# A change to a kernel

A Trainium2 kernel in raw Bass. Each change is traced through the code before it is run; then its result is given, and at the end why.

## The inputs

From the reference program:

~~~python
D_MODEL = 1024
BATCH = 1
SEQ = 512
DEPTH = 2
GRID_W = 64
NA_HEADS = 8
NA_HEAD_DIM = 64
NA_WIN_ROWS = 8
NA_WIN_COLS = 16
NA_W = NA_HEADS * NA_HEAD_DIM
RET_HEADS = 4
RET_QK_DIM = 128
RET_V_DIM = 256
RET_CHUNK = 128
RET_QK_W = RET_HEADS * RET_QK_DIM
RET_V_W = RET_HEADS * RET_V_DIM
ROPE_BASE = 10000.0
IN_SIZES = (NA_W, NA_W, NA_W, RET_QK_W, RET_QK_W, RET_V_W, RET_V_W, D_MODEL, D_MODEL)
IN_SPLITS = tuple(int(s) for s in np.cumsum(IN_SIZES)[:-1])
D_IN = int(sum(IN_SIZES))
D_FF = 2816
CONV_W = 3
PLE_DIM = 256
LN_EPS = 1e-5
GN_EPS = 1e-6
DEEPNORM_ALPHA = (2.0 * DEPTH) ** 0.25
DEEPNORM_BETA = (8.0 * DEPTH) ** -0.25
DEPTH_2 = 1
D_MIX = D_MODEL
D_POOL = D_MIX // 2
D_SSM = D_MIX - D_POOL
POOL_WINDOWS = (2, 4, 8, 16)
N_POOL_GROUPS = len(POOL_WINDOWS)
POOL_GROUP = D_POOL // N_POOL_GROUPS
SSM_GROUP = 16
N_SSM_GROUPS = D_SSM // SSM_GROUP
SSM_STATE = 64
D_FF_2 = -(-8 * D_MODEL // (3 * 256)) * 256
RMS_EPS = 1e-6
DT_MIN = 1e-3
DT_MAX = 1e-1
def setup_inputs(seed=0):
    out = dict(first_inputs(seed))
    for name, value in second_inputs(seed + 1).items():
        if name != "x":
            out[name + "_2"] = value
    return out
def setup_inputs(seed=0):
    import zlib
    import numpy as np
    out = dict(_drawn_inputs(seed))
    spreads = {}
    factors = {'na_rpb': 48.0,
     'ret_decay_b': 21.408,
     'w_branch_a': 5.518,
     'conv_b': 8.0,
     'norm_mix_2': 6.115,
     'pool_scale_2': 6.814,
     'lam_re_2': 64.0,
     'lam_im_2': 42.6,
     'log_dt_2': 43.52,
     'b_re_2': 60.344,
     'b_im_2': 60.392,
     'c_re_2': 59.288,
     'c_im_2': 59.08,
     'b_glu_2': 200.0,
     'norm_ffn_2': 16.581,
     'norm_final_2': 22.443,
     'ret_decay_f': 23.848,
     'ln1_b': 8.0,
     'ln2_b': 8.0}
    for name, (base, spread) in spreads.items():
        noise = np.random.default_rng([zlib.crc32(name.encode()), seed]).standard_normal(out[name].shape)
        drawn = base * np.exp(spread * noise) if base else spread * noise
        out[name] = __import__('jax').numpy.asarray(drawn.astype(out[name].dtype))
    for name, factor in factors.items():
        out[name] = (out[name] * factor).astype(out[name].dtype)
    return out
~~~

## The kernel

This version passes the check below. Parts that the changes do not touch are left out, as marked.

~~~python
import concourse.bass as bass
from concourse import mybir
from contextlib import ExitStack
F32 = mybir.dt.float32
F32R = mybir.dt.float32r
ALU = mybir.AluOpType
ACT = mybir.ActivationFunctionType
P = 128
T = 512
D = 1024
KT = D // P
DEPTH = 2
GRID_W, ROWS, WIN_ROWS, WIN_COLS = 64, 8, 8, 16
# ... lines 14 to 16 left out
KEYS = 4 * HC * ROWS
RET_H, RET_DK, RET_DV = 4, 128, 256
FF = 2816
FT = FF // P
PLE_T = 2
ALPHA = (2.0 * DEPTH) ** 0.25
# ... lines 23 to 28 stand in the diff
OUT0 = BR0 + BR_U
PLE0 = OUT0 + OUT_U
UP0 = PLE0 + PLE_U
DOWN0 = UP0 + UP_U
# ... lines 33 to 60 left out
NORM_C, POOLS_C, SKIP_C, BGLU_C, HALF_C, QUART_C, INV_C = 0, 24, 28, 32, 36, 38, 42
# ... lines 62 to 73 left out
OUT_ORDER, OUT_EARLY = (0, 1, 6, 7, 2, 3, 4, 5), 6
# ... lines 75 to 80 left out
def build(nc, a, out):
    ctx = ExitStack()
    with ctx:
        at = [nc.sbuf_base]
        def place(name, shape, dt=F32, offset=None):
            size = 4
            for s in shape[1:]:
                size *= s
            if offset is None:
                offset, at[0] = at[0], at[0] + (size + 31) // 32 * 32
            return nc.alloc_sbuf_tensor_at(name, shape, dt, offset=offset)
# ... lines 92 to 100 stand in the diff
        z = place("z", [P, KT, T])
        ident = place("ident", [P, P])
        mean_w = place("mean_w", [P, P])
        pick = place("pick", [P, 4, P])
# ... lines 105 to 109 left out
        decay = place("decay", [P, 2, DEPTH * RET_H])
        decay_a = place("decay_a", [P, 2 * DEPTH * RET_H])
        decay_b = place("decay_b", [P, 2 * DEPTH * RET_H])
        at[0] = (at[0] + 127) // 128 * 128
        c_at = at[0]
        rope = place("rope", [P, 2, T])
        delta = place("delta", [P, 7 * P])
        masks = place("masks", [P, 3, KEYS])
# ... lines 118 to 120 left out
        a_at = at[0]
# ... lines 122 to 137 left out
        bias = place("bias", [P, 2, KEYS], offset=z_at + 8192)
        bias_raw = place("bias_raw", [P, 2, 3 * P], offset=z_at + 12288)
        masks_raw = [place(f"masks_raw{i}", [P, 3, 3 * P], offset=o) for i, o in enumerate((a_at + 24576, z_at - KT * T * 4))]
# ... lines 141 to 144 left out
        r_lo = [place(f"r_{n}_lo", [P, T], F32R, offset=tmp_at + 6144 + 2048 * i) for i, n in enumerate("qk")]
        r_tmp = place("r_tmp", [P, T], offset=tmp_at + 10240)
        na_lo = [place(f"na_{n}_lo", [P, T], F32R, offset=tmp_at + 12288 + 2048 * i) for i, n in enumerate("qk")]
        r_v = place("r_v", [P, 4, RET_DV], F32R, offset=tmp_at + 12288)
        r_hi = [place(f"r_{n}_hi", [P, T], F32R, offset=tmp_at + 16384 + 2048 * i) for i, n in enumerate("qk")]
        sg = place("sg", [P, 2, T], offset=tmp_at + 16384)
        pt = place("pt", [P, 8, KEYS], offset=tmp_at + 20480)
        o_n = place("o_n", [P, 4, RET_DV], offset=tmp_at + 23552)
# ... lines 153 to 158 stand in the diff
        sq = [place(f"sq{i}", [P, T], offset=a_at + 8192 + 2048 * i) for i in range(4)]
        sq_out = [place(f"sq_out{i}", [P, T], offset=tmp_at + 2048 * i) for i in range(KT)]
        rstd = place("rstd", [P, T], offset=a_at + 16384)
        p_sig = [place(f"p_sig{i}", [P, T], offset=a_at + 18432 + 2048 * i) for i in range(4)]
        g_hi = place("g_hi", [P, FT, T], F32R, offset=a_at)
        g_lo = place("g_lo", [P, FT, T], F32R, offset=a_at + FT * T * 4)
        at[0] = max(at[0], a_at + 2 * FT * T * 4)
        z_sum_at = at[0]
# ... lines 167 to 232 left out
        U_BANK, S_BANK, T_BANK, Y_BANK, O_BANK = bank[0:2], bank[2:4], bank[4:6], bank[6], bank[7]
# ... lines 234 to 238 left out
        LN_SQ, LN_SHIFT = U_BANK[0][:, 0:P], S_BANK[1][:, 0:P]
        landed = [sem(f"unit_landed{i}") for i in range(RING)]
        hi_done = sem("unit_hi_done")
        lo_done = sem("unit_lo_done")
        unit_used = sem("unit_used")
# ... lines 244 to 250 stand in the diff
        delta_in, masks_in, cos_sin_in = sem("delta_in"), sem("masks_in"), sem("cos_sin_in")
        pe_params_in, decay_in = sem("ident_and_pick_in"), sem("decay_in")
        bias_in, bias_set, masks_set = sem("bias_in"), sem("bias_in_key_order"), sem("masks_in_key_order")
        na_hi, rope_hi, rope_lo, rv_hi = sem("na_qk_hi"), sem("rope_hi"), sem("rope_lo"), sem("ret_v_hi")
        pr_hi_s, pr_lo_s = sem("ret_scores_hi"), sem("ret_scores_lo")
        vt_done, v_ready = sem("v_turned"), sem("v_ready")
        dterm_copy, dtab_moved = sem("decay_rates_copied"), sem("decay_table_moved")
        dterm, dtab_ready = sem("decay_terms"), sem("decay_table_ready")
# ... lines 259 to 308 left out
        def stand(eng, passed):
            eng.sem_inc(passed, 1)
# ... lines 311 to 315 left out
        def in_key_order(copy, dst, src, done):
            for n, (block, half) in enumerate(((0, 1), (1, 0), (1, 1), (2, 0))):
                part = src[:, :, block * P:(block + 1) * P].rearrange("p m (r h c) -> p m r h c", r=ROWS, h=2)[:, :, :, half, :]
                copy(dst[:, :, 64 * n:64 * n + 64].rearrange("p m (r c) -> p m r c", r=ROWS), part).then_inc(done, 1)
# ... lines 320 to 332 left out
        def free_before(L, r, i=0):
            return L * (LAYER_R // 2) + i + r // 2 + 1
        def after_result(L, r, i=0):
            return bank_free[r % 2], free_before(L, r, i) + 1
        @block.sync
        def _(sp):
# ... lines 339 to 359 stand in the diff
                sp.dma_start(dst[:], a[src]).then_inc(params_in, 16)
            def load_halves(s, u, half):
                src = a["w"][u:u + 2][:, :, half * 4 * P:(half + 1) * 4 * P].rearrange("s p n -> p s n")
                sp.dma_start(stage[s][:, :, :].rearrange("p (s k) n -> p s (k n)", s=2), src).then_inc(landed[s], 16)
            mix_u = DEPTH * LAYER_U
            with sp.Fori(1, (mix_u + GLU_U0) // RING) as n:
                for s in range(RING):
                    sp.wait_ge(lo_done, n * RING + (s - RING + 1))
                    load(s, n * RING + s)
            for u in range(GLU_U0, GU_U0 + 2):
                s = u % RING
                sp.wait_ge(lo_done, mix_u + u - RING + 1)
# ... lines 372 to 379 left out
            with sp.Fori((mix_u + GU_U0 + 2) // RING, N_UNITS // RING) as n:
                for s in range(RING):
                    sp.wait_ge(lo_done, n * RING + (s - RING + 1))
                    load(s, n * RING + s)
            for first, end in ((0, 2), (2, 4), (4, 6), (6, 7), (7, 8)):
                sp.wait_ge(normed, MIX * 2 * KT + end)
                sp.dma_start(out[:, first:end, :], out_t[:, first:end, :]).then_inc(out_done, 16)
            sp.wait_ge(out_done, 16 * 5)
        @block.gpsimd
        def _(pool):
            def low_part(n, s):
                pool.wait_ge(hi_done, n * RING + (s + 1))
                pool.tensor_tensor(w_lo[s][:, :, :], stage[s][:, :, :], w_hi[s][:, :, :].bitcast(F32),
                                   ALU.subtract).then_inc(lo_done, 1)
# ... lines 394 to 409 left out
            def exp_rest(x, k, bits, pause):
# ... lines 411 to 414 left out
                ts(k, k, ROUND, None, ALU.subtract).then_inc(*step())
# ... lines 416 to 704 left out
        def _(pe):
# ... lines 706 to 709 left out
            def take_unit(L, u, i=0):
                pe.wait_ge(lo_done, L * LAYER_U + i + u + 1)
            def take_bank(L, r, i=0):
                pe.wait_ge(bank_free[r % 2], free_before(L, r, i))
                return U_BANK[r % 2]
            def wt(u, k):
                s = u % RING
                return w_hi[s][:, k, :], w_lo[s][:, k, :]
            def feature_unit(L, u, r, rhs, ui=0, ri=0, inside=lambda k: None):
# ... lines 719 to 723 left out
                mm.then_inc(unit_used, 1)
            def x_parts(k):
                return xh[:, k, :], xl[:, k, :]
# ... lines 727 to 729 left out
            def high_pass(dst, w, x, start):
                return pe.matmul(dst, w, x[0], start=start, stop=False)
            def low_pass(dst, w, x, stop):
                return pe.matmul(dst, w[0], x[1], start=False, stop=stop)
            def first_units(L, u, r, x_done, ui=0, ri=0, parts=x_parts, inside=lambda k: None, steps=range(2, KT + 2)):
                dst = [U_BANK[(r + i) % 2][:, :] for i in range(2)]
                for k in range(KT + 4):
                    inside(k)
                    second = [c for c in range(KT) if steps[c] == k]
                    for i, low, c in ((0, False, k), (0, True, k - 1), (1, False, second[0] if second else -1), (1, True, k - 4)):
                        if not 0 <= c < KT:
                            continue
                        if low:
                            if i == 0:
                                pe.wait_ge(x_lo, x_done + (c + 1))
                            mm = low_pass(dst[i], wt(u + i, c), parts(c), c == KT - 1)
                            if c == KT - 1:
                                mm.then_inc(unit_used, 1)
                        else:
                            if c == 0:
                                pe.wait_ge(hi_done, L * LAYER_U + ui + (u + i + 1))
                                take_bank(L, r + i, ri)
                            if i == 0:
                                pe.wait_ge(x_hi, x_done + (c + 1))
                            high_pass(dst[i], wt(u + i, c)[0], parts(c), c == 0)
# ... lines 755 to 760 stand in the diff
                    if half == 0 and b % 2 == 0:
                        take_bank(L, r + b // 2, ri)
                    dst = U_BANK[(r + b // 2) % 2][:, b % 2 * RET_DV:(b % 2 + 1) * RET_DV]
                    for k in range(4):
                        s = (u + half) % RING
                        w_pair = [x[s][:, 2 * k:2 * k + 2, :].rearrange("p f n -> p (f n)") for x in (w_hi, w_lo)]
                        c = 4 * half + k
# ... lines 768 to 774 stand in the diff
                    for r in range(2):
                        pe.wait_ge(*after_result(L, r, ri))
                        pe.wait_ge(s_free[r], it * 6 + 1)
                        pe.wait_ge(ot_read, it * 2 + (r + 1))
                    for j in range(CB):
                        keys = slice(first_key(j), first_key(j) + KEYS)
                        for n, (a_, b_) in enumerate(((0, 0), (0, 1), (1, 0))):
# ... lines 782 to 788 left out
                def turn_v():
                    pe.wait_ge(*after_result(L, 2, ri))
# ... lines 791 to 807 left out
                def pv():
# ... lines 809 to 811 left out
                    for j in range(CB):
                        for m, (cols, slot) in enumerate(key_chunks(j)):
                            for hh in range(2):
                                r0 = hh * NA_DH
# ... lines 816 to 822 stand in the diff
                feature_unit(L, 3, 3, x_parts, ui, ri)
                feature_unit(L, 4, 4, x_parts, ui, ri)
                turn_probs(0)
                turn_probs(1)
                token_units(L, 5, 5, 0, ui, ri)
                turn_probs(2)
                turn_probs(3)
                token_units(L, 5, 5, 1, ui, ri)
# ... lines 831 to 838 left out
                for r in (5, 6):
                    pe.wait_ge(*after_result(L, r, ri))
# ... lines 841 to 856 left out
            def branches(L, i):
                ui, ri = i * 8, i * 5
# ... lines 859 to 862 left out
                for m in range(4):
# ... lines 864 to 869 left out
                    mm.then_inc(unit_used if m % 2 else mid_done, 1)
# ... lines 871 to 893 left out
            def mean_square(n, total, last):
# ... lines 895 to 898 left out
                square_sum(last, False, True).then_inc(square_mean, 1)
# ... lines 900 to 1007 left out
            def mixer():
# ... lines 1009 to 1057 left out
                def half_units(u0, r0, count, ready, parts, inside=lambda u: None, together=False):
                    for u in range(count):
# ... lines 1060 to 1063 left out
                        for h, k in order:
# ... lines 1065 to 1068 left out
                            if k == SP_T - 1:
                                mm.then_inc(unit_used if h else mid_done, 1)
# ... lines 1071 to 1077 left out
                for k in range(KT + 1):
                    if k < KT:
                        pe.wait_ge(x_hi, n0 * KT + (k + 1))
                        for u in range(3):
                            high_passes(dst[u][:, :], wt(MIN_U0 + u, k), xm_parts(k), k == 0)
                    if k:
                        pe.wait_ge(x_lo, n0 * KT + k)
                        for u in range(3):
                            mm = low_pass(dst[u][:, :], wt(MIN_U0 + u, k - 1), xm_parts(k - 1), k == KT)
                            if k == KT:
                                mm.then_inc(unit_used, 1)
# ... lines 1089 to 1092 left out
                unit_tiles(3, O_BANK, range(3, KT)).then_inc(unit_used, 1)
# ... lines 1094 to 1124 left out
                first_units(MIX, GU_U0, GU_R0, (n0 + 1) * KT, inside=second_norm)
                for m in range(2, 4):
                    feature_unit(MIX, GU_U0 + m, GU_R0 + m, x_parts)
                with pe.Fori(1, FT // 2) as j:
                    for m in range(4):
                        feature_unit(MIX, GU_U0 + m, GU_R0 + m, x_parts, j * 4, j * 2)
                down(MIX, MDOWN_U0, MDOWN_R0, lambda k: (gu_lo, k + 1))
                mean_square(n0 + 2, rstd_3, sq_3[(KT - 1) % 4])
# ... lines 1133 to 1140 stand in the diff
                out_proj(L)
                ple(L)
                with pe.Fori(0, FT // 2) as j:
                    for m in range(4):
                        feature_unit(L, UP0 + m, UP_R0 + m, x_parts, j * 4, j * 2)
# ... lines 1146 to 1148 left out
        def _(act):
            copied = lambda dst, part: act.activation(dst, part, ACT.Copy)
            def round_ahead(L, u, i=0):
                n = u + 3
                s = n % RING
                act.wait_ge(landed[s], (L * (LAYER_U // RING) + n // RING + 1) * 16 + i * (16 // RING))
                act.wait_ge(unit_used, L * LAYER_U + i + (u + 1))
# ... lines 1156 to 1164 stand in the diff
                def copy_blocks(u, dst, scale, blocks):
                    unit_result(L, u, ui)
                    return act.activation(dst.rearrange("p (b r c) -> p b r c", b=blocks.shape[1], r=ROWS), blocks, ACT.Copy, scale=scale)
                def ret_score_hi(m):
                    act.wait_ge(s_free[m % 2], it * 6 + (4 + m // 2 + 2))
                    act.activation(pr_hi[:, m, :], pr[m % 2][:, :], ACT.Copy).then_inc(pr_hi_s, 1)
# ... lines 1171 to 1180 left out
                copy_blocks(0, na_q[:, :], NA_DH ** -0.5, block_view(U_BANK[0][:, :])).then_inc(na_hi, 1)
                round_ahead(L, 0, ui)
                act.wait_ge(x_lo, (L * 2 + 1) * KT)
                act.wait_ge(unit_used, L * LAYER_U + t * 12 + 1)
                act.dma_start(bias_raw[:, :, :].rearrange("p h n -> p (h n)"),
                              a["bias"][bass.ds(it, 1)].rearrange("s p n -> p (s n)")).then_inc(bias_in, 16)
                copy_blocks(1, na_k[:, :], 1.0, key_view(U_BANK[1][:, :])).then_inc(na_hi, 1)
                round_ahead(L, 1, ui)
                act.activation(warm[:, :], ln_eps[:, :], ACT.Exp)
                round_ahead(L, 2, ui)
                act.wait_ge(bias_in, it * 16 + 16)
                in_key_order(copied, bias, bias_raw, bias_set)
# ... lines 1193 to 1202 stand in the diff
                round_ahead(L, 3, ui)
                copy_out(3, r_q[:, :])
                exps(1)
                round_ahead(L, 4, ui)
# ... lines 1207 to 1209 left out
                round_ahead(L, 5, ui)
                for k, x in enumerate((r_q, r_k)):
                    act.wait_ge(rope_ready, it * 2 + (k + 1))
                    act.activation(r_hi[k][:, :], x[:, :], ACT.Copy).then_inc(rope_hi, 1)
# ... lines 1214 to 1223 stand in the diff
                    round_ahead(L, 7 + f, ui)
                    unit_result(L, 7 + f, ui)
                    act.activation(sg[:, f, :], U_BANK[(7 + f) % 2][:, :], ACT.Sigmoid).then_inc(sig_ready, 1)
                    if f == 0:
                        act.wait_ge(pv_done, it + 1)
                        act.activation(ya[:, bass.ds(t, 1), :].rearrange("p s (r b c) -> p (s r) b c", r=ROWS, b=CB),
                                       Y_BANK[:, :].rearrange("p (b r c) -> p r b c", b=CB, r=ROWS), ACT.Copy)\
# ... lines 1231 to 1233 left out
                act.activation(gn_std, gn_mv[:, :, 1], ACT.Sqrt, bias=gn_eps[:, :]).then_inc(std_ready, 1)
                for g in range(3):
# ... lines 1236 to 1238 left out
                    act.activation(gates[:, bass.ds(t * 3 + g, 1), :].rearrange("p s n -> p (s n)"),
                                   U_BANK[(9 + g) % 2][:, :], ACT.Sigmoid).then_inc(bank_free[(9 + g) % 2], 1)
            def branches(L, i):
                ui = i * 8
                it = L * 2 + i
                for g in range(2):
                    round_ahead(L, BR0 + g, ui)
                    unit_result(L, BR0 + g, ui)
                    act.activation(gates[:, bass.ds(i * 2 + (12 + g), 1), :].rearrange("p s n -> p (s n)"),
                                   U_BANK[g][:, :], ACT.Sigmoid).then_inc(bank_free[g], 1)
                for u in range(2, 4):
                    round_ahead(L, BR0 + u, ui)
                for m in range(4):
                    round_ahead(L, BR0 + 4 + m, ui)
                    act.wait_ge(merged, it * 4 + (m + 1))
                    act.activation(merged_p[:, bass.ds(i * 4 + m, 1), :].rearrange("p s n -> p (s n)"),
                                   m_tmp[m % 2][:, :], ACT.Copy).then_inc(merged_hi, 1)
            def split_branch_inputs(L):
                act.wait_ge(ya_ready, L * 4 + 4)
                act.wait_ge(ot_read, L * 8 + 10)
                act.activation(ya_hi[:, :, :], ya[:, :, :], ACT.Copy).then_inc(br_hi, 1)
                for h in range(2):
                    act.activation(yb_hi[:, 4 * h:4 * h + 4, :], yb[:, 4 * h:4 * h + 4, :], ACT.Copy).then_inc(br_hi, 1)
# ... lines 1262 to 1276 left out
            def norm(L, which):
# ... lines 1278 to 1284 left out
                act.activation(rstd[:, 0:P], rstd[:, 3 * P:4 * P], ACT.Sqrt, bias=ln_eps[:, :]).then_inc(lstd, 1)
# ... lines 1286 to 1289 left out
                elif which:
                    act.wait_ge(dterm, (L * 4 + 4) * 3 + 3)
                    act.activation(d_tab[:, :], d_next[:, :], ACT.Copy).then_inc(dtab_moved, 1)
                else:
                    round_ahead(L, PLE0)
                def mixer_high(k):
                    act.wait_ge(x_ready, n * KT + (k + 1))
                    act.activation(xm_hi[:, k, :], z[:, k, :], ACT.Copy, scale=mpar[:, NORM_C + k:NORM_C + k + 1]).then_inc(x_hi, 1)
                for k in range(KT):
                    b = lnp[:, bass.ds(L, 1), 2 * which + 1, k]
                    act.wait_ge(normed, n * KT + (k + 1))
                    if not to_mixer:
                        act.activation(xh[:, k, :], p_sig[k % 4][:, :], ACT.Identity, bias=b).then_inc(x_hi, 1)
                    act.activation(z[:, k, :], p_sig[k % 4][:, :], ACT.Identity, bias=b).then_inc(x_ready, 1)
# ... lines 1304 to 1314 left out
            def up(L, j):
                it = L * FT + j * 2
                for c in range(2):
                    for half, buf in ((0, conv_a), (1, conv_b)):
# ... lines 1319 to 1322 left out
                        act.activation(buf[c][:, :], U_BANK[half][:, :], ACT.Identity,
                                       scale=convp[:, bass.ds(L, 1), 1, ch].rearrange("p l c -> p (l c)"),
                                       bias=convp[:, bass.ds(L, 1), 3, ch].rearrange("p l c -> p (l c)")).then_inc(conv_mid, 1)
# ... lines 1326 to 1339 left out
            def mixer():
# ... lines 1341 to 1343 left out
                def b_apart(j):
# ... lines 1345 to 1348 left out
                    for h in range(2):
                        act.activation(w_b2[:, j, :, :, h, :].rearrange("p c q n -> p (c q) n"),
                                       w_b[:, j, :, :, :].rearrange("p c q n -> p (c q) n"), ACT.Copy,
                                       scale=mpar[:, HALF_C + h:HALF_C + h + 1]).then_inc(wb_apart, 1)
                def pool_out(g):
                    scale = mpar[:, POOLS_C + g:POOLS_C + g + 1]
# ... lines 1355 to 1376 left out
                for h in range(4):
                    act.activation(k_conv[:, :, :, h * 2 * SCH:(h + 1) * 2 * SCH].rearrange("p q k n -> p (q k) n"),
                                   T_BANK[0][:, 0:SP_T * BT * 2 * SCH].rearrange("p (a n) -> p a n", n=2 * SCH), ACT.Copy,
                                   scale=mpar[:, QUART_C + h:QUART_C + h + 1]).then_inc(kernel_ready, 1)
                ahead(3)
                def scan_table(q):
# ... lines 1383 to 1386 left out
                    act.activation(scan_tab[q % 2][:, :, 1:NB], st[:, 4, 4 * q:4 * q + 4].unsqueeze(2).to_broadcast([P, 4, NB - 1]),
                                   ACT.Copy).then_inc(scan_rates, 1)
# ... lines 1389 to 1399 left out
                def gate(m):
# ... lines 1401 to 1406 left out
                    act.activation(glu_sig[m % 2][:, :], U_BANK[m % 2][:, :], ACT.Sigmoid,
                                   bias=mpar[:, BGLU_C + m:BGLU_C + m + 1]).then_inc(bank_free[m % 2], 1)
                def ssm_high(m):
                    act.wait_ge(y_ssm, m + 1)
                    act.activation(mix_hi[:, SP_T + m, :], u_all[:, SP_T + m, :], ACT.Copy).then_inc(mix_hi_s, 1)
# ... lines 1412 to 1429 left out
                for m in range(KT):
# ... lines 1431 to 1433 left out
                    act.activation(xh[:, m, :], z[:, m, :], ACT.Copy,
                                   scale=mpar[:, NORM_C + KT + m:NORM_C + KT + m + 1]).then_inc(x_hi, 1)
                root(n0 + 1, rstd_2, (square_mean, 2))
                with act.Fori(0, FT // 2) as j:
                    for c in range(2):
# ... lines 1439 to 1444 left out
                        act.activation(g_hi[:, bass.ds(j * 2 + c, 1), :].rearrange("p s n -> p (s n)"), hidden[c][:, :],
                                       ACT.Copy).then_inc(gu_hi, 1)
# ... lines 1447 to 1456 left out
            act.sem_inc(bank_free[0], 1)
            act.sem_inc(bank_free[1], 1)
            act.dma_start(decay[:], a["decay"]).then_inc(decay_in, 16)
            act.wait_ge(consts_set, 2)
            act.activation(warm[:, :], ln_eps[:, :], ACT.Copy)
# ... lines 1462 to 1484 stand in the diff
                with act.Fori(0, 2) as i:
                    branches(L, i)
                sqrt_table()
                for k in range(KT):
                    round_ahead(L, OUT0 + k)
                    if k == 0:
                        act.wait_ge(p_in, L * 16 + 16)
                        act.activation(p_hi[:, :, :], p_raw[:, :, :], ACT.Copy).then_inc(p_hi_s, 1)
# ... lines 1493 to 1507 left out
                else:
                    act.wait_ge(g_lo_s, (L + 1) * FT)
                    act.dma_start(delta[:, :], a["delta"]).then_inc(delta_in, 16)
                    act.dma_start(masks_raw[1][:, :, :], a["masks"]).then_inc(masks_in, 16)
                    act.dma_start(rope[:, :, :], a["rope"]).then_inc(cos_sin_in, 16)
                for k in range(DOWN_U):
# ... lines 1514 to 1518 left out
                    if L < DEPTH - 1 and k == 8:
                        act.wait_ge(masks_in, L * 16 + 32)
# ... lines 1521 to 1528 left out
        def _(dve):
            def unit_result(L, u, i=0):
                dve.wait_ge(unit_used, L * LAYER_U + i + (u + 2))
            def decay_table(it, d_tab, d_tmp):
                dve.tensor_copy(lg_now, decay[:, :, bass.ds(it, 1)].rearrange("p d s -> p (d s)")).then_inc(dterm_copy, 1)
                dve.wait_ge(dterm_copy, it + 1)
                dve.tensor_scalar(d_tmp[:, :], delta[:, :], 0.0, lg_now[:, 1:2], ALU.min, ALU.mult).then_inc(dterm, 1)
# ... lines 1536 to 1542 stand in the diff
                    return s_free[n % 2], it * 6 + (n // 2 + 2)
                def mask_scores(p):
                    dve.wait_ge(bias_set, it * 4 + 4)
                    def add_bias(i):
                        cols = key_cols(i // 2)
                        dve.wait_ge(score_done, it * 12 + (i // 4 * 4 + i % 2 + 3))
                        dve.tensor_tensor(s_t[:, i, cols], score_tile(i // 2, i % 2)[:, score_cols(i // 2)],
                                          bias[:, i % 2, cols], ALU.add)\
# ... lines 1551 to 1575 left out
                def cross_half(k):
# ... lines 1577 to 1581 left out
                    dve.tensor_tensor(r_tmp[0:half, :], U_BANK[r % 2][half:P, :], rope[0:half, 1, :], ALU.mult).then_inc(rope_sin, 1)
                    dve.tensor_tensor(r_tmp[half:P, :], U_BANK[r % 2][0:half, :], rope[half:P, 1, :], ALU.mult)\
                        .then_inc(bank_free[r % 2], 1)
                def rotate(k, x):
                    r = 3 + k
                    dve.tensor_tensor(x[:, :], x[:, :], rope[:, 0, :], ALU.mult).then_inc(rope_cos, 1)
                    dve.wait_ge(bank_free[r % 2], free_before(L, r, ri) + 1)
# ... lines 1589 to 1591 left out
                def na_low(i, hi, scale):
                    dve.wait_ge(na_hi, it * 2 + (i + 1))
                    blocks, n, view = (CB, P, block_view) if i == 0 else (HB, 64, key_view)
                    for b in range(blocks):
                        part = slice(b * n, (b + 1) * n)
                        op = dve.scalar_tensor_tensor(out=na_lo[i][:, part].rearrange("p (r c) -> p r c", r=ROWS),
                                                      in0=view(U_BANK[i][:, :])[:, b], scalar=scale,
                                                      in1=hi[:, part].rearrange("p (r c) -> p r c", r=ROWS).bitcast(F32),
                                                      op0=ALU.mult, op1=ALU.subtract)
# ... lines 1601 to 1606 stand in the diff
                negate_max(0)
                mask_scores(2)
                mask_scores(3)
                negate_max(1)
# ... lines 1611 to 1613 left out
                rotate(0, r_q)
                cross_half(1)
                normalise(1)
                rotate(1, r_k)
# ... lines 1618 to 1623 stand in the diff
                    dve.tensor_tensor(r_v_lo[:, blocks, :].rearrange("p n c -> p (n c)"), U_BANK[r % 2][:, :],
                                      r_v[:, blocks, :].rearrange("p n c -> p (n c)").bitcast(F32), ALU.subtract)\
                        .then_inc(bank_free[r % 2], 1)
                dve.wait_ge(dtab_ready, it + 1)
# ... lines 1628 to 1632 left out
                def decayed_low(m):
                    dve.wait_ge(pr_hi_s, it * 4 + (m + 1))
                    dve.tensor_tensor(pr_lo[:, m, :], pr[m % 2][:, :], pr_hi[:, m, :].bitcast(F32), ALU.subtract).then_inc(pr_lo_s, 1)
# ... lines 1636 to 1672 left out
            def split_branch_inputs(L):
                dve.wait_ge(br_hi, L * 3 + 1)
                dve.tensor_tensor(ya_lo[:, :, :], ya[:, :, :], ya_hi[:, :, :].bitcast(F32), ALU.subtract).then_inc(br_lo, 1)
                for h in range(2):
                    dve.wait_ge(br_hi, L * 3 + (2 + h))
                    q = slice(4 * h, 4 * h + 4)
                    dve.tensor_tensor(yb_lo[:, q, :], yb[:, q, :], yb_hi[:, q, :].bitcast(F32), ALU.subtract).then_inc(br_lo, 1)
            def branches(L, i):
                ui, ri = i * 8, i * 5
# ... lines 1682 to 1684 left out
                for m in range(4):
# ... lines 1686 to 1690 left out
                    dve.tensor_tensor(g_a(m), U_BANK[r % 2][:, :], g_a(m), ALU.mult).then_inc(bank_free[r % 2], 1)
                for m in range(4):
                    r = BR_R0 + 6 + m
                    unit_result(L, BR0 + 4 + m, ui)
                    dve.tensor_tensor(g_b(m), U_BANK[r % 2][:, :], g_b(m), ALU.mult).then_inc(bank_free[r % 2], 1)
                    dve.wait_ge(bank_free[r % 2], free_before(L, r, ri) + 1)
                    dve.tensor_tensor(m_tmp[m % 2][:, :], g_a(m), g_b(m), ALU.add).then_inc(merged, 1)
                    dve.wait_ge(merged_hi, it * 4 + (m + 1))
                    dve.tensor_tensor(merged_p[:, bass.ds(i * 4 + (8 + m), 1), :].rearrange("p s n -> p (s n)"), m_tmp[m % 2][:, :],
                                      merged_p[:, bass.ds(i * 4 + m, 1), :].rearrange("p s n -> p (s n)").bitcast(F32),
                                      ALU.subtract).then_inc(merged_lo, 1)
            def residual_out(L):
# ... lines 1703 to 1705 left out
                def centre(k):
# ... lines 1707 to 1710 left out
                    scale = KT / OUT_EARLY / (ALPHA if k == KT - 1 else 1.0)
# ... lines 1712 to 1736 left out
            def norm(L, which):
# ... lines 1738 to 1750 left out
                def scale(k):
# ... lines 1752 to 1809 left out
            def residual_down(L):
# ... lines 1811 to 1833 left out
                for m in range(KT):
                    last = (m + 1) * FT - 1
# ... lines 1836 to 1959 left out
            def mixer():
# ... lines 1961 to 1997 left out
                def add_half(m, r, u, mid):
# ... lines 1999 to 2002 left out
                    dve.tensor_tensor(z[:, m, :], z[:, m, :], U_BANK[r % 2][:, :], ALU.add).then_inc(bank_free[r % 2], 1)
# ... lines 2004 to 2038 left out
                def scaled_low(k):
                    dve.wait_ge(x_hi, (n0 + 1) * KT + (k + 1))
                    dve.scalar_tensor_tensor(out=xl[:, k, :], in0=z[:, k, :], scalar=mpar[:, NORM_C + KT + k:NORM_C + KT + k + 1],
                                             in1=xh[:, k, :].bitcast(F32), op0=ALU.mult, op1=ALU.subtract).then_inc(x_lo, 1)
# ... lines 2043 to 2053 left out
                with dve.Fori(0, FT // 2) as j:
                    for c in range(2):
                        unit_result(MIX, GU_U0 + 2 * c, j * 4)
                        dve.tensor_tensor(scaled[c][:, :], U_BANK[0][:, :], rms_sb[:, :], ALU.mult).then_inc(bank_free[0], 1)
                        unit_result(MIX, GU_U0 + 2 * c + 1, j * 4)
                        dve.tensor_tensor(hidden[c][:, :], U_BANK[1][:, :], rms_sb[:, :], ALU.mult).then_inc(bank_free[1], 1)
# ... lines 2060 to 2064 left out
                        dve.tensor_tensor(g_lo[:, g, :].rearrange("p s n -> p (s n)"), hidden[c][:, :],
                                          g_hi[:, g, :].rearrange("p s n -> p (s n)").bitcast(F32), ALU.subtract).then_inc(gu_lo, 1)
                done = 0
                for m in range(KT):
                    last = (m + 1) * FT - 1
# ... lines 2070 to 2074 left out
                    dve.tensor_tensor(z[:, m, :], z[:, m, :], U_BANK[m % 2][:, :], ALU.add).then_inc(bank_free[m % 2], 1)
                last_norm(n0 + 2)
            for b in range(2):
                dve.sem_inc(s_free[b], 1)
            dve.sem_inc(ot_read, 2)
            dve.sem_inc(o_norm, 4)
            dve.memset(ln_eps[:, :], LN_EPS).then_inc(consts_set, 1)
            dve.memset(warm[:, :], 0.0).then_inc(consts_set, 1)
# ... lines 2083 to 2111 stand in the diff
                with dve.Fori(0, 2) as i:
                    branches(L, i)
                dve.wait_ge(mpar_in, 16)
                residual_out(L)
# ... lines 2116 to 2184 left out
def layout(inp):
# ... lines 2186 to 2213 left out
    masks = np.zeros((P, 3, 3, ROWS, 16), f32)
    for m, j in enumerate((0, 1, CB - 1)):
        q = 16 * j + cols
        first = np.clip(q - WIN_COLS // 2, 0, GRID_W - WIN_COLS)
# ... lines 2218 to 2220 left out
        masks[:, m] = np.tile(neg, (ROWS, 1, 1))[:, :, None, :]
# ... lines 2222 to 2261 left out
~~~

## The check

Each version is built for the chip and then run in the instruction-level simulator with its race detector on. The run must end, and the outputs must be finite and agree with the reference within bounds. A version can fail by a data race, a semaphore race, a deadlock, NaN or inf, wrong values, a read of memory that it has not written, or a refusal by the build. The simulator fills memory that was never written with NaN and refuses most reads of bytes that still belong to an earlier tile.

## Change 1, to the kernel above

~~~diff
--- before.py
+++ after.py
@@ -23,6 +23,8 @@
 LN_EPS, GN_EPS, RMS_EPS = 1e-5, 1e-6, 1e-6
 RING = 4
 UT = 8
+FIRST_PIECES = ((0, 2), (2, 4), (4, 8))
+FIRST_X = ((0, 1), (1, 2), (2, 3), (3, 4), (4, 6), (6, 8))
 ATT_U, BR_U, OUT_U, PLE_U, UP_U, DOWN_U = 4 * 12, 2 * 8, 8, 10, 2 * FT, FT
 ATT0 = 0
 BR0 = ATT0 + ATT_U
@@ -92,9 +94,13 @@
         def sem(name):
             return ctx.enter_context(nc.semaphore(name))
         at[0] = (at[0] + 31) // 32 * 32
+        ring_at = at[0]
         stage = [place(f"stage{i}", [P, UT, P]) for i in range(RING)]
         w_hi = [place(f"w_hi{i}", [P, UT, P], F32R) for i in range(RING)]
         w_lo = [place(f"w_lo{i}", [P, UT, P], F32R) for i in range(RING)]
+        first_stage = place("first_stage", [P, 2, UT, P], offset=ring_at)
+        first_hi = place("first_hi", [P, 2, UT, P], F32R, offset=ring_at + RING * UT * P * 4)
+        first_lo = place("first_lo", [P, 2, UT, P], F32R, offset=ring_at + 2 * RING * UT * P * 4)
         xh = place("xh", [P, KT, T], F32R)
         xl = place("xl", [P, KT, T], F32R)
         z_at = at[0]
@@ -153,6 +159,7 @@
         pr = [place(f"pr{i}", [P, T], offset=tmp_at + 23552 + 2048 * i) for i in range(2)]
         d_tmp = place("d_tmp", [P, 7 * P], offset=tmp_at + 23552)
         d_tab = place("d_tab", [P, 7 * P])
+        d_first_tmp = place("d_first_tmp", [P, 7 * P], offset=a_at + 40960)
         d_next = place("d_next", [P, 7 * P], offset=z_at - 4096)
         d_next_tmp = place("d_next_tmp", [P, 7 * P], offset=z_at - 8192)
         m_tmp = [place(f"m_tmp{i}", [P, T], offset=z_at + 2048 * i) for i in range(2)]
@@ -244,7 +251,9 @@
         mid_done = sem("mid_unit_result_done")
         bank_free = [sem(f"unit_bank_free{i}") for i in range(2)]
         params_in = sem("params_in")
-        x_in = [sem(f"x_in{i}") for i in range(5)]
+        x_in = [sem(f"x_in{i}") for i in range(len(FIRST_X))]
+        first_in = [sem(f"first_units_in{i}") for i in range(len(FIRST_PIECES))]
+        first_hi_s, first_lo_s = sem("first_units_hi"), sem("first_units_lo")
         consts_set = sem("consts_set")
         x_hi, x_lo = sem("x_hi"), sem("x_lo")
         decay_step = sem("decay_step")
@@ -339,21 +348,29 @@
             def load(s, u):
                 src = a["w"][u] if isinstance(u, int) else a["w"][bass.ds(u, 1)].rearrange("s p n -> p (s n)")
                 sp.dma_start(stage[s][:, :, :].rearrange("p t n -> p (t n)"), src).then_inc(landed[s], 16)
-            def load_x(i, first, end):
+            def load_x(i):
+                first, end = FIRST_X[i]
                 sp.dma_start(z[:, first:end, :], a["x"][:, first:end, :]).then_inc(x_in[i], 16)
-            load(0, 0)
-            load_x(0, 0, 1)
-            load_x(1, 1, 2)
-            load(1, 1)
-            for h in range(1, 4):
-                load_x(1 + h, 2 * h, 2 * h + 2)
+            def load_first(i):
+                first, end = FIRST_PIECES[i]
+                sp.dma_start(first_stage[:, :, first:end, :].rearrange("p s k n -> p s (k n)"),
+                             a["w"][0:2][:, :, first * P:end * P].rearrange("s p n -> p s n")).then_inc(first_in[i], 16)
+            load_first(0)
+            load_x(0)
+            load_x(1)
+            load_first(1)
+            load_x(2)
+            load_x(3)
+            load_first(2)
+            load_x(4)
+            load_x(5)
             load(2, 2)
-            sp.dma_start(delta[:, :], a["delta"]).then_inc(delta_in, 16)
             load(3, 3)
+            sp.dma_start(masks_raw[0][:, :, :], a["masks"]).then_inc(masks_in, 16)
             for dst, src in ((ident, "ident"), (pick, "pick")):
                 sp.dma_start(dst[:], a[src]).then_inc(pe_params_in, 16)
-            sp.dma_start(masks_raw[0][:, :, :], a["masks"]).then_inc(masks_in, 16)
             sp.dma_start(rope[:, :, :], a["rope"]).then_inc(cos_sin_in, 16)
+            sp.dma_start(delta[:, :], a["delta"]).then_inc(delta_in, 16)
             sp.dma_start(dt[:, 0, :], a["log_dt"]).then_inc(log_dt_in, 16)
             sp.dma_start(mpar[:, :], a["mpar"]).then_inc(mpar_in, 16)
             for dst, src in ((lnp, "lnp"), (convp, "convp")):
@@ -755,6 +772,30 @@
                             if c == 0:
                                 take_unit(L, u + i, ui)
                             high_pass(dst[i], wt(u + i, c)[1], parts(c), False)
+            def opening_units(steps):
+                for k in range(KT + 4):
+                    second = [c for c in range(KT) if steps[c] == k]
+                    for i, low, c in ((0, False, k), (0, True, k - 1), (1, False, second[0] if second else -1), (1, True, k - 4)):
+                        if not 0 <= c < KT:
+                            continue
+                        piece = [n for n, (first, _) in enumerate(FIRST_PIECES) if first == c]
+                        if low:
+                            if i == 0:
+                                pe.wait_ge(x_lo, c + 1)
+                            mm = low_pass(U_BANK[i][:, :], wt(i, c), x_parts(c), c == KT - 1)
+                            if c == KT - 1:
+                                mm.then_inc(unit_used, 1)
+                        else:
+                            if c == 0:
+                                take_bank(0, i)
+                            if i == 0:
+                                pe.wait_ge(x_hi, c + 1)
+                                if piece:
+                                    pe.wait_ge(first_hi_s, piece[0] + 1)
+                            high_pass(U_BANK[i][:, :], wt(i, c)[0], x_parts(c), c == 0)
+                            if i == 0 and piece:
+                                pe.wait_ge(first_lo_s, piece[0] + 1)
+                            high_pass(U_BANK[i][:, :], wt(i, c)[1], x_parts(c), False)
             def token_units(L, u, r, half, ui=0, ri=0):
                 take_unit(L, u + half, ui)
                 for b in range(4):
@@ -768,7 +809,7 @@
                         mm = passes(dst, (xh[:, c, b * P:(b + 1) * P], xl[:, c, b * P:(b + 1) * P]), w_pair,
                                     c == 0 and b % 2 == 0, c == KT - 1 and b % 2 == 1)
                 mm.then_inc(unit_used, 1)
-            def attention(L, t):
+            def attention(L, t, opening=False):
                 it = L * 4 + t
                 ui, ri = t * 12, t * 6
                 def scores():
@@ -816,7 +857,10 @@
                                 mm = pe.matmul(Y_BANK[r0:r0 + NA_DH, j * P:(j + 1) * P], na_v[:, slot, r0:r0 + NA_DH],
                                                pt[:, 2 * j + hh, cols], start=m == 0, stop=m == 1)
                     mm.then_inc(pv_done, 1)
-                first_units(L, 0, 0, L * 2 * KT, ui, ri, steps=(1, 2, 3, 4, 5, 7, 8, 9) if L else range(2, KT + 2))
+                if opening:
+                    opening_units(steps=(0, 1, 2, 3, 5, 7, 8, 9))
+                else:
+                    first_units(L, 0, 0, L * 2 * KT, ui, ri, steps=(1, 2, 3, 4, 5, 7, 8, 9) if L else range(2, KT + 2))
                 feature_unit(L, 2, 2, x_parts, ui, ri)
                 scores()
                 turn_v()
@@ -1133,8 +1177,9 @@
                 spread(n0 + 2, rstd_3)
             pe.sem_inc(unit_used, 1)
             pe.wait_ge(consts_set, 4)
+            attention(0, 0, opening=True)
             for L in range(DEPTH):
-                with pe.Fori(0, 4) as t:
+                with pe.Fori(0 if L else 1, 4) as t:
                     attention(L, t)
                 with pe.Fori(0, 2) as i:
                     branches(L, i)
@@ -1156,9 +1201,22 @@
                 act.activation(w_hi[s][:, :, :], stage[s][:, :, :], ACT.Copy).then_inc(hi_done, 1)
             def unit_result(L, u, i=0):
                 act.wait_ge(unit_used, L * LAYER_U + i + (u + 2))
-            def attention(L, t):
+            def decay_logs():
+                act.wait_ge(decay_in, 16)
+                flat = decay[:, :, :].rearrange("p d n -> p (d n)")
+                act.activation(decay_a[:, :], flat, ACT.Abs).then_inc(decay_step, 1)
+                act.wait_ge(decay_step, 1)
+                act.activation(decay_a[:, :], decay_a[:, :], ACT.Exp, scale=-1.0).then_inc(decay_step, 1)
+                act.wait_ge(decay_step, 2)
+                act.activation(decay_a[:, :], decay_a[:, :], ACT.Ln, bias=1.0).then_inc(decay_step, 1)
+            def attention(L, t, opening=False):
                 it = L * 4 + t
                 ui = t * 12
+                def decay_powers():
+                    act.wait_ge(dterm, it * 3 + 3)
+                    if L:
+                        act.wait_ge(dtab_moved, L)
+                    act.activation(d_tab[:, :], d_tab[:, :], ACT.Exp).then_inc(dtab_ready, 1)
                 def copy_out(u, dst):
                     unit_result(L, u, ui)
                     act.activation(dst, U_BANK[u % 2][:, :], ACT.Copy).then_inc(rope_in, 1)
@@ -1193,10 +1251,8 @@
                 v_blocks = key_view(U_BANK[0][:, :])
                 copy_blocks(2, r_tmp[:, 64:T], 1.0, v_blocks[:, 0:HB - 1])
                 copy_blocks(2, r_tmp[:, 0:64], 1.0, v_blocks[:, HB - 1:HB]).then_inc(bank_free[0], 1)
-                act.wait_ge(dterm, it * 3 + 3)
-                if L:
-                    act.wait_ge(dtab_moved, L)
-                act.activation(d_tab[:, :], d_tab[:, :], ACT.Exp).then_inc(dtab_ready, 1)
+                if not opening:
+                    decay_powers()
                 act.wait_ge(vt_done, it + 1)
                 act.activation(na_v[:, :, :].rearrange("p b n -> p (b n)"), O_BANK[:, :], ACT.Copy).then_inc(v_ready, 1)
                 exps(0)
@@ -1214,10 +1270,14 @@
                 probs_t(2)
                 probs_t(3)
                 round_ahead(L, 6, ui)
+                if opening:
+                    decay_logs()
                 unit_result(L, 6, ui)
                 for r in (5, 6):
                     act.activation(r_v[:, 2 * (r - 5):2 * (r - 4), :].rearrange("p n c -> p (n c)"), U_BANK[r % 2][:, :], ACT.Copy)\
                         .then_inc(rv_hi, 1)
+                if opening:
+                    decay_powers()
                 for m in range(4):
                     ret_score_hi(m)
                 for f in range(2):
@@ -1462,23 +1522,26 @@
             def first_high(n):
                 act.wait_ge(landed[n], 16)
                 act.activation(w_hi[n][:, :, :], stage[n][:, :, :], ACT.Copy).then_inc(hi_done, 1)
-            first_high(0)
+            def first_piece_high(i):
+                first, end = FIRST_PIECES[i]
+                act.wait_ge(first_in[i], 16)
+                act.activation(first_hi[:, :, first:end, :].rearrange("p s k n -> p s (k n)"),
+                               first_stage[:, :, first:end, :].rearrange("p s k n -> p s (k n)"), ACT.Copy).then_inc(first_hi_s, 1)
+            act.sem_inc(landed[0], 16)
+            act.sem_inc(landed[1], 16)
             for k in range(KT):
-                if k < 2 or k % 2 == 0:
-                    act.wait_ge(x_in[k if k < 2 else 1 + k // 2], 16)
+                for i, (first, _) in enumerate(FIRST_PIECES):
+                    if first == k:
+                        first_piece_high(i)
+                for i, (first, _) in enumerate(FIRST_X):
+                    if first == k:
+                        act.wait_ge(x_in[i], 16)
                 act.activation(xh[:, k, :], z[:, k, :], ACT.Copy).then_inc(x_hi, 1)
-                if k == 1:
-                    first_high(1)
+            act.sem_inc(hi_done, 2)
             first_high(2)
-            act.wait_ge(decay_in, 16)
-            flat = decay[:, :, :].rearrange("p d n -> p (d n)")
-            act.activation(decay_a[:, :], flat, ACT.Abs).then_inc(decay_step, 1)
-            act.wait_ge(decay_step, 1)
-            act.activation(decay_a[:, :], decay_a[:, :], ACT.Exp, scale=-1.0).then_inc(decay_step, 1)
-            act.wait_ge(decay_step, 2)
-            act.activation(decay_a[:, :], decay_a[:, :], ACT.Ln, bias=1.0).then_inc(decay_step, 1)
+            attention(0, 0, opening=True)
             for L in range(DEPTH):
-                with act.Fori(0, 4) as t:
+                with act.Fori(0 if L else 1, 4) as t:
                     attention(L, t)
                 split_branch_inputs(L)
                 act.dma_start(p_raw[:, :, :], a["p"][bass.ds(L, 1)].rearrange("s p k n -> p (s k) n")).then_inc(p_in, 16)
@@ -1536,7 +1599,14 @@
                 dve.tensor_scalar(d_tab[:, :], delta[:, :], 0.0, lg_now[:, 0:1], ALU.max, ALU.mult).then_inc(dterm, 1)
                 dve.wait_ge(dterm, it * 3 + 2)
                 dve.tensor_tensor(d_tab[:, :], d_tab[:, :], d_tmp[:, :], ALU.subtract).then_inc(dterm, 1)
-            def attention(L, t, last=False):
+            def decay_rates():
+                dve.wait_ge(decay_step, 3)
+                flat = decay[:, :, :].rearrange("p d n -> p (d n)")
+                dve.tensor_scalar(decay_b[:, :], flat, 0.0, None, ALU.min).then_inc(decay_step, 1)
+                dve.wait_ge(decay_step, 4)
+                dve.tensor_tensor(flat, decay_b[:, :], decay_a[:, :], ALU.subtract).then_inc(decay_step, 1)
+                dve.wait_ge(decay_step, 5)
+            def attention(L, t, opening=False, last=False):
                 it = L * 4 + t
                 ui, ri = t * 12, t * 6
                 def after_score(n):
@@ -1601,6 +1671,9 @@
                     op.then_inc(bank_free[i], 1)
                 na_low(0, na_q, NA_DH ** -0.5)
                 na_low(1, na_k, 1.0)
+                if opening:
+                    dve.wait_ge(masks_in, 16)
+                    in_key_order(dve.tensor_copy, masks, masks_raw[0], masks_set)
                 dve.wait_ge(masks_set, L * 4 + 4)
                 mask_scores(0)
                 mask_scores(1)
@@ -1618,6 +1691,10 @@
                 for k, x in enumerate((r_q, r_k)):
                     dve.wait_ge(rope_hi, it * 2 + (k + 1))
                     dve.tensor_tensor(r_lo[k][:, :], x[:, :], r_hi[k][:, :].bitcast(F32), ALU.subtract).then_inc(rope_lo, 1)
+                if opening:
+                    decay_rates()
+                    dve.wait_ge(delta_in, 16)
+                    decay_table(0, d_tab, d_first_tmp)
                 for r in (5, 6):
                     dve.wait_ge(rv_hi, it * 2 + (r - 4))
                     blocks = slice(2 * (r - 5), 2 * (r - 4))
@@ -2083,29 +2160,23 @@
             dve.memset(mean_w[:, :], 1.0 / D).then_inc(consts_set, 1)
             dve.memset(gn_eps[:, :], GN_EPS).then_inc(consts_set, 1)
             dve.memset(rms_eps[:, :], RMS_EPS).then_inc(rms_set, 1)
-            def first_low(n):
-                dve.wait_ge(hi_done, n + 1)
-                dve.tensor_tensor(w_lo[n][:, :, :], stage[n][:, :, :], w_hi[n][:, :, :].bitcast(F32), ALU.subtract).then_inc(lo_done, 1)
-            first_low(0)
+            def first_piece_low(i):
+                first, end = FIRST_PIECES[i]
+                hi, lo, raw = (x[:, :, first:end, :].rearrange("p s k n -> p s (k n)") for x in (first_hi, first_lo, first_stage))
+                dve.wait_ge(first_hi_s, i + 1)
+                dve.tensor_tensor(lo, raw, hi.bitcast(F32), ALU.subtract).then_inc(first_lo_s, 1)
             for k in range(KT):
-                if k == 2:
-                    first_low(1)
+                for i, (first, _) in enumerate(FIRST_PIECES):
+                    if first == k:
+                        first_piece_low(i)
                 dve.wait_ge(x_hi, k + 1)
                 dve.tensor_tensor(xl[:, k, :], z[:, k, :], xh[:, k, :].bitcast(F32), ALU.subtract).then_inc(x_lo, 1)
-            dve.wait_ge(decay_step, 3)
-            flat = decay[:, :, :].rearrange("p d n -> p (d n)")
-            dve.tensor_scalar(decay_b[:, :], flat, 0.0, None, ALU.min).then_inc(decay_step, 1)
-            dve.wait_ge(decay_step, 4)
-            dve.tensor_tensor(flat, decay_b[:, :], decay_a[:, :], ALU.subtract).then_inc(decay_step, 1)
-            dve.wait_ge(decay_step, 5)
+            dve.wait_ge(first_lo_s, len(FIRST_PIECES))
+            dve.sem_inc(lo_done, 2)
+            attention(0, 0, opening=True)
             for L in range(DEPTH):
                 stand(dve, dve_passed)
-                if L == 0:
-                    dve.wait_ge(delta_in, 16)
-                    decay_table(0, d_tab, d_tmp)
-                    dve.wait_ge(masks_in, 16)
-                    in_key_order(dve.tensor_copy, masks, masks_raw[0], masks_set)
-                with dve.Fori(0, 3) as t:
+                with dve.Fori(0 if L else 1, 3) as t:
                     attention(L, t)
                 attention(L, 3, last=True)
                 split_branch_inputs(L)
~~~

### Trace

1. Hunks in order.
- Constants: `FIRST_PIECES` (k 0-2, 2-4, 4-8), `FIRST_X` (six pieces of z).
- `first_stage`, `first_hi`, `first_lo`: [P,2,8,128] aliases over ring slots 0 and 1.
- `d_first_tmp`: 3584 B at `a_at + 40960`.
- Semaphores: six `x_in`, three `first_in`, `first_hi_s`, `first_lo_s`.
- SP: units 0 and 1 load in three pieces on `first_in`; masks move earlier, delta later.
- PE: `opening_units` on `U_BANK[0..1]`; attention(0,0) peeled, loop from 1.
- ACT: `decay_logs`, `decay_powers` moved into the opening trip; `first_piece_high`; `sem_inc` on `landed[0]`, `landed[1]`, `hi_done`.
- DVE: `decay_rates`, mask reorder and `decay_table(0, ...)` moved into the opening trip; `first_piece_low`; `sem_inc(lo_done, 2)`; `stand` now follows the opening trip.

2. Aliases. A slot is 8·128·4 = 4096 B. `first_stage` covers `ring_at`..+8192, so stage0 and stage1. `first_hi` at +16384 covers w_hi0 and w_hi1; `first_lo` at +32768 covers w_lo0 and w_lo1. Element (s,k,n) lies at s·4096 + k·512 + 4n, equal to `w_hi[s][:, k, :]`. PE reads under the ring names; the kernel is raw Bass and already aliases by offset, and every byte is written by the three pieces, which cover k 0..7. No space is added by the ring aliases; `d_first_tmp` ends at `a_at + 44544`, inside the 90112 B of `g_hi`/`g_lo`.

3. `opening_units`, by hand. Unit 0 high at k=c waits `x_hi ≥ c+1`, and at c = 0, 2, 4 waits `first_hi_s ≥ 1, 2, 3`, then `first_lo_s ≥ 1, 2, 3` before the w_lo pass. Unit 1 high: steps (0,1,2,3,5,7,8,9) put c=0..3 at k=0..3, c=4 at k=5, c=7 at k=9; each comes at or after unit 0's same c, whose waits cover both s. Low passes: unit 0 at k=c+1 with `x_lo ≥ c+1`, unit 1 at k=c+4, last at k=11. Unit 1's low for c=4 is at k=8, after its high at k=5; `start` sits at c=0 only. `take_bank(0,i)` needs `bank_free ≥ 1`, given by ACT's opening `sem_inc`. `unit_used` reaches 2 and 3, as before.

4. `landed[0]`, `landed[1]`. ACT adds 16 each at the start, replacing the DMAs. `round_ahead(0,1)` has n=4, s=0 and waits (0+1+1)·16 = 32: ACT's 16 plus the unit 4 load, which SP issues after `lo_done ≥ 1`. That follows DVE's waits on ACT increments issued after the `sem_inc`, so the order of the two increments is fixed.

5. `hi_done`. `act.sem_inc(hi_done, 2)` has no wait in front of it. The Trainium skill, "PSUM — Partial Sum Buffer", says a sequencer-only semaphore instruction waits only for dispatch of earlier engine work, not completion. Who waits for `hi_done` ≤ 2? The removed `first_low` did, `first_units` did in trip 0 and is replaced. Pool's `low_part` waits n·4+s+1, so 3 for slot 2: 2 plus `first_high(2)`'s completion. The `sem_inc` precedes `first_high(2)` on one queue, so 3 can only mean that activation. Pool's loop start is in lines left out; units 0 and 1 were DVE's before the change too.

6. `lo_done`. Old order: DVE `first_low(0)` gives 1; `first_low(1)` gives 2 at k=2, before `xl` for k=2..7. Pool's `low_part` for slot 2 waits `hi_done ≥ 3`, after `first_high(2)`, which follows `xh` for k=7 on ACT; nothing there tied it to DVE's `first_low(1)` except `hi_done`, and the two increments of value 1 still need an order. Pool lines 416-704 are left out, so whatever wait Pool holds before slot 2 is not printed.

7. New order. DVE adds 2 only after the whole k loop: `dve.wait_ge(first_lo_s, len(FIRST_PIECES))`, `dve.sem_inc(lo_done, 2)`. This sits behind `xl` for k=7, which waits `x_hi ≥ 8`. ACT runs `xh` k=7, `sem_inc(hi_done, 2)`, `first_high(2)` with `landed[2] ≥ 16`. Pool then does `tensor_tensor(w_lo[2], ...).then_inc(lo_done, 1)`. Does anything printed order Pool's +1 after DVE's +2? `low_part` holds only `pool.wait_ge(hi_done, n * RING + (s + 1))`. ACT's path to `hi_done` = 3 waits on `first_in`, `x_in`, `landed[2]` only, never on DVE.

8. The waiters. SP's first loop trip, n=1, s=0: `sp.wait_ge(lo_done, 4 + (0 - 4 + 1))` = 1, then `load(0, 4)` overwrites stage0. s=1 waits 2 and overwrites stage1. Value 1 can be met by Pool's +1 or by DVE's jump to 2. If Pool's comes first, the DMA into stage0 is unordered with DVE's `first_piece_low(2)` read of `first_stage`. In timing DVE likely arrives first, since it needs one 512-column op after `x_hi` = 8 while Pool needs a DMA landing, an ACT copy and its own op; the order is still not enforced. PE's `take_unit(0,2)` needs 3, which takes both, and is sound. SP's wait on 3 (s=2) likewise.

9. Resolving against the passing code. There the same ambiguity would exist on printed lines alone: value 2 from `first_low(1)` or from Pool's slot 2, even value 1, as ACT never waited on DVE. That version passes, so the unprinted Pool opening must hold an order, most plausibly a `lo_done ≥ 2` wait, which DVE's +2 alone meets in the new code, Pool being the only other printed writer. Step 7's gap is therefore not shown to be new; the diff removes no Pool wait. A wait of another form cannot be excluded from the print.

10. Decay chain in the opening trip. ACT: `round_ahead(0,6)`, `decay_logs` (`decay_step` 1..3), `unit_result(6)`, `rv_hi` 1 and 2, `decay_powers` waits `dterm ≥ 3`. DVE: `rope_lo`, `decay_rates` (waits 3, gives 4, 5), `delta_in ≥ 16`, `decay_table` gives `dterm` 3, then `rv_hi`. Cycle? ACT's `decay_logs` follows `rope_hi`, `probs_t` and unit 6's waits, needing DVE only up to `rope_lo`, all before `decay_rates`. `decay_table` needs nothing later from ACT. DVE's `dtab_ready ≥ 1` comes after `decay_powers`, before `ret_score_hi`'s `s_free` demands. Counts are unchanged: no cycle.

11. `d_first_tmp`. The old `d_tmp` aliases `pr` and `o_n` and is avoided. `masks_raw[0]` spans `a_at + 24576`..29184, disjoint from 40960. `tmp_at` and the tensors of lines 122-137 are left out, so overlap with live tensors cannot be summed. It is written by the `min` op and read after `dterm ≥ 2`.

12. Masks. `masks_raw[0]` is now read after `na_low`, behind `masks_in ≥ 16`; `masks_set ≥ 4` follows, then `mask_scores`. Whether `a_at + 24576` is written in early attention depends on the same omitted placements. The SP reorder touches separate semaphores.

13. `stand(dve, dve_passed)` now fires after the opening trip; the count is the same. `Fori(1,4)` and `Fori(1,3)` keep `it` = 1..3 with `last=True` at 3 on DVE.

14. Weighing. No fault certain on every schedule appears in the printed lines. The riskiest new access is the unit 4 DMA into stage0 against the piece reads; on DVE's side `dve.wait_ge(first_lo_s, len(FIRST_PIECES))` closes it, while the order against Pool's increment rests on omitted lines. Next in rank are the two unverifiable placements. The forecast is a pass, with a semaphore race on `lo_done` the main alternative.

Verdict before the run: it passes the check (chance of passing: 62 in 100).

### Result

The version read memory that it had not written, or went out of bounds.

~~~text
RuntimeError: Attempt to read data for sbuf tensor w_hi0_53 (id: 10) accessed memory that's potentially conflicting with
  - first_hi_62 (line 93, 
~~~

## Trying a fix

The message refuses a read of `w_hi0` because its bytes conflict with `first_hi`. Line 93 belongs to `first_hi`: with two lines added above, it is the `return` in `place`; the rest is cut. `first_hi` starts at `ring_at` + 16384, the address of `w_hi0`. `first_piece_high` writes it, then `opening_units` reads `wt(0, 0)[0]`, which is `w_hi0`, never written under that name. Step 2 held the addresses equal and took that as enough; these bytes still belong to `first_hi`. The change's `wt(i, c)` calls set it off. Both units and both parts need reads through the tensors that were written. Reading `first_hi` and `first_lo` there keeps the piecewise loads; a copy into ring tensors would add work. The `w_lo` pass and the low pass hold the same slip.

~~~diff
--- before.py
+++ after.py
@@ -783,5 +783,5 @@
                             if i == 0:
                                 pe.wait_ge(x_lo, c + 1)
-                            mm = low_pass(U_BANK[i][:, :], wt(i, c), x_parts(c), c == KT - 1)
+                            mm = low_pass(U_BANK[i][:, :], (first_hi[:, i, c, :], first_lo[:, i, c, :]), x_parts(c), c == KT - 1)
                             if c == KT - 1:
                                 mm.then_inc(unit_used, 1)
@@ -793,8 +793,8 @@
                                 if piece:
                                     pe.wait_ge(first_hi_s, piece[0] + 1)
-                            high_pass(U_BANK[i][:, :], wt(i, c)[0], x_parts(c), c == 0)
+                            high_pass(U_BANK[i][:, :], first_hi[:, i, c, :], x_parts(c), c == 0)
                             if i == 0 and piece:
                                 pe.wait_ge(first_lo_s, piece[0] + 1)
-                            high_pass(U_BANK[i][:, :], wt(i, c)[1], x_parts(c), False)
+                            high_pass(U_BANK[i][:, :], first_lo[:, i, c, :], x_parts(c), False)
             def token_units(L, u, r, half, ui=0, ri=0):
                 take_unit(L, u + half, ui)
~~~

All three kinds of pass now read the tensors that ACT and DVE wrote, with the same addresses, shapes and F32R type. Counts and space stay as they were. Later units write `w_hi0` and `w_lo0` before reading them. What may have been hidden is the order of `lo_done` increments between DVE and Pool, or an overlap of `d_first_tmp` or `masks_raw[0]` with a live tensor at a left-out placement. Those are the main doubts; a pass is more likely. Chance of passing: 73 in 100.

The patched version passed the check.

The pass confirms the naming mismatch and that no second fault lay behind it in this check. The three edits were tested together, so none is proven alone; the patched version was not run on a chip. The addresses, waits and operations are those of the failing version, so the patch only gives the check the writer's name and gives up nothing. The pass does not show which left-out line orders Pool's `lo_done` increment.

## Why change 1 failed

The rule that decides the case comes from the check's text and the message: most reads, these included, are refused where their bytes still belong to another tensor, whatever the addresses and semaphores say. Before the change `first_high(0)`, `first_high(1)` and `first_low` wrote slots 0 and 1 through `w_hi` and `w_lo`, the names `wt` returns. By the code only the checker objects: the addresses coincide, and the waits on `first_hi_s` and `first_lo_s` order the reads.

The trace in hindsight. Step 2 went wrong. Its byte arithmetic is right, and it noted the deciding fact: "PE reads under the ring names; the kernel is raw Bass and already aliases by offset". It assumed that overlapping placements elsewhere license a write under one name and a read under another. The check's text states the refusal, and the diff shows the old writers removed.

Step 3 traced the waits of these same reads correctly, but order does not transfer ownership. Step 7's list of ACT's waits, "never on DVE", is false as written, and step 9 repeats it: the printed `act.wait_ge(consts_set, 2)` waits on DVE's `memset` increments. Those come before the pieces, so they do not order `lo_done`. Step 9 set the `lo_done` question aside by supposing an unprinted Pool wait. The patched version leaves those lines alone and passes, which fits an order being held there; the wait itself is still not printed. Step 14's "No fault certain on every schedule" was false: these reads occur on every schedule, from the first opening matmul.

To carry over. When a change places a new tensor at the offset of existing ones, check for each first read which name last wrote those bytes: this simulator refuses most reads under one tensor after a write under another, whatever semaphores order them. Read through the tensor that was written, or make both views slices of one tensor.
